# A change to a kernel

A Trainium2 kernel in raw Bass for eight cores. Each change is traced through the code before it is run; then its result is given, and at the end why.

## The inputs

From the reference program:

~~~python
D_MODEL = 2048
BATCH = 4
SEQ = 2048
DEPTH = 1
DEC_BATCH = 128
DEC_SEQ = 4
PAST_LEN = 16384
D_MIX = D_MODEL
D_POOL = D_MIX // 2
D_SSM = D_MIX - D_POOL
POOL_WINDOWS = (2, 4, 8, 16)
N_POOL_GROUPS = len(POOL_WINDOWS)
POOL_GROUP_DIM = D_POOL // N_POOL_GROUPS
POOL_BUF = max(POOL_WINDOWS) - 1
SSM_GROUP_CH = 16
N_SSM_GROUPS = D_SSM // SSM_GROUP_CH
SSM_STATE = 64
N_MEM = 256
N_XHEADS = 4
XHEAD_DIM = D_MODEL // N_XHEADS
D_FF = 5632
CONV_W = 3
CONV_BUF = CONV_W - 1
ALPHA = (2.0 * DEPTH) ** 0.25
BETA = (8.0 * DEPTH) ** -0.25
LN_EPS = 1e-5
~~~

## The kernel

This version passes the check below. Parts that the changes do not touch are left out, as marked.

~~~python
import numpy as np
import contextlib
import concourse.bass as bass
import concourse.mybir as mybir
from concourse.bass_utils import run_bass_kernel_spmd
F32 = mybir.dt.float32
BF16 = mybir.dt.bfloat16
AF = mybir.ActivationFunctionType
ALU = mybir.AluOpType
AX = mybir.AxisListType
NCORES = 8
D = 2048
KC = 16
DP = 1024
G = 64
NST = 64
CH = 16
DFF = 5632
FC = 44
# ... lines 20 to 36 left out
NPW = 48
# ... lines 38 to 44 left out
OFF_UUP = 100352
OFF_BT = 104640
# ... lines 47 to 49 left out
OFF_E = 139520
OFF_XOWN = 165888
OFF_XT = 172288
OFF_LNT = 192800
# ... lines 54 to 57 left out
B_BF = 6
class Signals:
# ... lines 60 to 67 left out
    def up(self, name, key, by=1):
        s = self.sem(name)
        self.count[name] += by
        self.table[name, key] = self.count[name]
        return s, by
    def dma(self, name, key):
        return self.up(name, key, 16)
    def at(self, name, key):
        return self.sem(name), (1 if self.known is None else self.known[name, key])
# ... lines 77 to 84 left out
        self.bank, self.before, self.after, self.level, self.turn = [], [], [], {}, 0
# ... lines 86 to 93 left out
def build_program(nc, sig, io):
    def din(name, shape):
        io["ins"][name] = nc.dram_tensor(name, list(shape), F32, kind="ExternalInput").ap()
        return io["ins"][name]
    def dout(name, shape):
        return nc.dram_tensor(name, list(shape), F32, kind="ExternalOutput").ap()
    def sb(name, shape, dt, off):
        nbytes = int(np.prod(shape[1:])) * (2 if dt == BF16 else 4)
        assert off % 32 == 0 and off + nbytes <= SB_END, (name, off, nbytes)
        return nc.alloc_sbuf_tensor_at(name, list(shape), dt, offset=SB_BASE + off).ap()
    xp = din("xp", [8, 128, KC, 128])
    xo = din("xo", [8, 128, KC, 128])
# ... lines 106 to 113 stand in the diff
    ssm_in.update({n: din(n, [128, 32, CH]) for n in ("bre", "bim", "cre", "cim")})
    mvals = din("mvals", [128, NPW])
    cst_bf = din("cst_bf", [128, 320])
    dskT = din("dskT", [128, G])
    h0_d = din("h0", [128, 2, 32, 16])
    w_glu = din("w_glu", [2, 128, 8, 512])
    b_glu = din("b_glu", [128, 8])
    xr = din("xr", [128, KC, NCOL])
    w_out = din("w_out", [8, 128, KC, 256])
    ones_d = din("ones_bf", [128, 128])
    ln_d = {n: din(n, [128, KC]) for n in ("ln1_g", "ln1_b", "ln2_g", "ln2_b", "ln3_g", "ln3_b")}
    memT = din("memT", [128, KC, NMEM])
    w_k = din("w_k", [8, 128, KC, 256])
    w_v = din("w_v", [8, 128, KC, 256])
    w_q = din("w_q", [8, 128, KC, 256])
    w_o = din("w_o", [8, 128, KC, 256])
    kTs = din("kTs", [16, 128, KC, NMEM])
    vs = din("vs", [16, 128, 2, D])
    w_gate = din("w_gate", [22, 128, KC, 256])
# ... lines 133 to 142 stand in the diff
    p_mem_v = dout("p_mem_v", [2, 128, D])
    p_conv = dout("p_conv", [128, FC, 2])
    s_conv = dout("s_conv", [128, FC, 16, 2])
    yT = dout("yT", [128, KC, NCOL])
    PS = [nc.alloc_psum_tensor("psb%d" % i, [128, 512], F32).ap() for i in range(6)]
    PSBF = [nc.alloc_psum_tensor("psbf%d" % i, [128, 1024], BF16).ap() for i in range(2)]
    Xre = sb("Xre", [128, 32, 8, CH], BF16, 0)
    Xim = sb("Xim", [128, 32, 8, CH], BF16, 8192)
    Yre = sb("Yre", [128, 32, 17, CH], BF16, OFF_Y)
    Yim = sb("YimN", [128, 32, 17, CH], BF16, OFF_Y + 17408)
    A = [sb("A%d" % i, [128, 32, NPW], F32, OFF_Y + 6144 * i) for i in range(4)]
    PWre = sb("PWre", [128, 32, NPW], F32, 51200)
    PWim = sb("PWim", [128, 32, NPW], F32, 57344)
    UT = sb("UT", [128, G, 2, K1], BF16, OFF_UT)
    sm, o = {}, OFF_UT
    for n in ("bre", "bim", "cre", "cim", "BBre", "BBim", "ncim"):
        sm[n] = sb("sm_" + n, [128, 32, CH], F32, o); o += 2048
# ... lines 160 to 162 left out
    UUP = sb("UUP", [128, G, 8, CH], BF16, OFF_UUP)
    UUO = sb("UUO", [128, G, 8, CH], BF16, OFF_UUO)
    XPRE = [sb("XPRE%d" % i, [128, KC, 128], BF16, OFF_UUO + 4096 * i) for i in range(4)]
    WIS = [sb("WIS%d" % i, [128, KC, 512], BF16, OFF_WIS + 16384 * i) for i in range(2)]
    XOWN = sb("XOWN", [128, 8, KC, 128], BF16, OFF_XOWN)
    o = OFF_MISC
    XSH = sb("XSH", [128, KC, 96], BF16, o)
# ... lines 170 to 199 stand in the diff
    H0 = sb("H0", [128, 2, 32, 16], F32, o); o += 4096
# ... lines 201 to 206 stand in the diff
    o += 4096
    TMP = [sb("TMP%d" % par, [128, 2, 128], F32, o + 1024 * par) for par in range(2)]
    Z2 = sb("Z2", [MR, 8, 16, 8, CH], BF16, 161792)
# ... lines 210 to 213 left out
    BT = sb("BTt", [128, KC, NCOL], BF16, OFF_BT)
# ... lines 215 to 219 left out
    MT = sb("MT", [128, KC, NMEM], BF16, OFF_BT)
    STG = [sb("STG%d" % i, [128, 256], F32, OFF_BT + 8192 + 2048 * i) for i in range(2)]
# ... lines 222 to 227 left out
    GS = sb("GS", [128, 16, 6], F32, o); o += 384
    AS = sb("AS", [128, 16, 4], F32, o); o += 256
    CW = sb("CW", [128, FC, 4], F32, o); o += 704
    FL = sb("FL", [128, 1], F32, o)
    SCV = sb("SCV", [128, FC, 16, 2], F32, OFF_LNT)
    PCV = sb("PCV", [128, FC, 2], F32, OFF_LNT + 5632)
    SL = sb("SL", [128, NCOL], BF16, OFF_LNT + 5632 + 352)
    UE = [sb("UE%d" % i, [128, NCOL], BF16, OFF_LNT + 8768 + 2208 * i) for i in range(2)]
    ACTG = [sb("ACTG%d" % i, [128, 8, NCOL], BF16, OFF_BT + 17440 * i) for i in range(2)]
# ... lines 237 to 240 left out
    t_us = [tiles.new() for _ in range(2)]
    TR_ORDER = [("p", i) for i in range(8)] + [("o", i) for i in range(8)] + [("s", i) for i in range(2)]
    t_tr = {k: tiles.new(B_BF + i % 2) for i, k in enumerate(TR_ORDER)}
    t_p = {m: (tiles.new(), tiles.new(), tiles.new(drains=2)) for m in range(8)}
# ... lines 245 to 252 left out
        for g2 in (2 * q, 2 * q + 1):
# ... lines 254 to 292 left out
    def n_f(gi):
        return 8 if gi < NGRP - 1 else FC - 8 * (NGRP - 1)
# ... lines 295 to 305 left out
    before = tiles.before
# ... lines 307 to 309 left out
    def full(t):
        return sig.sem("tile_full"), t + 1
# ... lines 312 to 317 left out
        return sig.up("bank%d_drained" % tiles.bank[t], t)
    def drained(t, n=None):
        v = tiles.after[t] if n is None else before[t] + n
# ... lines 321 to 331 stand in the diff
        w_free[key] = last_in.get(slot)
        last_in[slot] = last_tile
        w_view[key] = buf[:, 0:kcw * ncols].rearrange("p (k n) -> p k n", n=ncols)
    for m in range(8):
        plan_load("ip", m, ("ip", m), KC, 128, t_p[m][2])
    j = 0
    for b in range(2):
        plan_load("main", j, ("glu", b), 8, 512, t_glu[4 * b + 3][2]); j += 1
    for b in range(8):
        plan_load("main", j, ("out", b), KC, 256, t_out[2 * b + 1][2]); j += 1
    for b in range(8):
        plan_load("main", j, ("k", b), KC, 256, t_k[2 * b + 1]); j += 1
    for b in range(8):
        plan_load("main", j, ("v", b), KC, 256, t_v[b, 1]); j += 1
    for b in range(8):
        plan_load("main", j, ("q", b), KC, 256, t_q[2 * b + 1][2]); j += 1
    for q in range(16):
        i_last = 36 + 4 * q + 3
        plan_load("main", j, ("sk", q), KC, NMEM, t_s[i_last]); j += 1
        plan_load("main", j, ("sv", q), 2, D, t_o[i_last]); j += 1
    for b in range(8):
        plan_load("main", j, ("wo", b), KC, 256, t_wo[2 * b + 1][2]); j += 1
    last_in["3a"] = last_in["3b"] = last_in[3]
    for b in range(22):
        plan_load("gu", 2 * b, ("g", b), KC, 256, t_g[2 * b + 1][2])
        plan_load("gu", 2 * b + 1, ("u", b), KC, 256, t_up[2 * b + 1][2])
    j = 0
    for gi in range(NGRP):
        for nb in range(8):
            plan_load("dn", j, ("d", gi, nb), n_f(gi), 256, t_dn[gi, 2 * nb + 1][2]); j += 1
# ... lines 362 to 366 left out
    def pe_program(pe):
# ... lines 368 to 380 left out
        for half in range(2):
            t = t_us[half]
# ... lines 383 to 387 left out
        pe.wait_ge(*drained(t_u["o", 1, 7]))
        for src, i in TR_ORDER:
            t = t_tr[src, i]
# ... lines 391 to 398 stand in the diff
            else:
                U = UUP if src == "p" else UUO
# ... lines 401 to 403 left out
        for m in range(8):
            W = w_view["ip", m]
            pe.wait_ge(*w_ready(("ip", m)))
            ta, tb, tc = t_p[m]
            for t in t_p[m]:
# ... lines 409 to 418 left out
        def stage_a1(q):
            for par in range(2):
                pe.wait_ge(*free(t_b[q, par]))
            for gi in range(2):
                g2 = 2 * q + gi
                pe.wait_ge(*sig.at("d4", g2))
                for part, Xt in ((0, Xre), (1, Xim)):
                    for par in range(2):
                        ins = pe.matmul(out=bank(t_b[q, par])[:, gi * 256:(gi + 1) * 256], lhsT=sc_view(Xt[prow[par], g2, :, :]),
                                        rhs=D4[g2 % 4][prow[par], 4 * part:4 * part + 4, :].rearrange("p a n -> p (a n)"),
# ... lines 429 to 447 left out
        for i in (("o", 6), ("o", 7), ("s", 0), ("s", 1)):
            pe.wait_ge(*drained(t_tr[i]))
# ... lines 450 to 453 left out
        pe.wait_ge(*sig.at("wpl", 0))
        for m in range(8):
            g = m // 2
            if m % 2 == 0:
                pe.wait_ge(*sig.at("pt_done", 2 * g + 1))
# ... lines 459 to 466 left out
        def stage_a2(q):
            for par in range(2):
                pe.wait_ge(*free(t_t[q, par]))
            for gi in range(2):
                g2 = 2 * q + gi
# ... lines 472 to 477 left out
        def stage_b2(q):
# ... lines 479 to 485 left out
            for gi in range(2):
                g2 = 2 * q + gi
# ... lines 488 to 655 left out
    def evacuate(eng, is_act, out, src):
        if is_act:
            return eng.activation(out=out, in_=src, func=AF.Copy)
        return eng.tensor_copy(out=out, in_=src)
    def tr_copies(eng, me):
        eng.wait_ge(*sig.at("table_step", "last_y"))
        for n, (src, i) in enumerate(TR_ORDER):
            if (n % 2 == 0) != (me == "act"):
                continue
            t = t_tr[src, i]
# ... lines 666 to 672 left out
    def act_program(act):
# ... lines 674 to 681 left out
        for src, half, s8 in U_ORDER:
# ... lines 683 to 685 left out
            act.activation(out=U[:, 32 * half:32 * half + 32, s8, :], in_=bank(t).rearrange("p (g c) -> p g c", c=CH),
                           func=AF.Copy).then_inc(*drain(t))
        for half in range(2):
            t = t_us[half]
            act.wait_ge(*full(t))
            act.activation(out=UUs4[:, 32 * half:32 * half + 32, :], in_=bank(t)[0:64, :].rearrange("p (g c) -> p g c", c=CH),
                           func=AF.Copy).then_inc(*drain(t))
        tr_copies(act, "act")
        act.wait_ge(*sig.at("e_zero", 1))
        for m in range(8):
            ta, tb, _ = t_p[m]
            e0 = E[m % 2]
# ... lines 698 to 706 stand in the diff
                act.wait_ge(*full(t))
                act.activation(out=BCT[q % 2][par].rearrange("p g t n -> p (g t n)"), in_=bank(t), func=AF.Copy).then_inc(*drain(t))
        bct_copies(0)
        for q in range(16):
            if q + 1 < 16:
                bct_copies(q + 1)
            for g2 in (2 * q, 2 * q + 1):
                t = t_sp[g2]
                act.wait_ge(*full(t))
# ... lines 716 to 721 stand in the diff
                act.activation(out=ABT[:, m, c0:c1], in_=bank(t)[:, 0:c1 - c0], func=AF.Copy, scale=PSC[:, m:m + 1]).then_inc(*drain(t))
        def t_copies(q):
            for par in range(2):
                t = t_t[q, par]
                act.wait_ge(*drained(t, 1))
                act.activation(out=TDO[q % 2][par][:, :, 128:256], in_=bank(t).rearrange("p (g n) -> p g n", g=2)[:, :, 128:256],
                               func=AF.Copy).then_inc(*drain(t))
        t_copies(0)
        for q in range(16):
            if q + 1 < 16:
                t_copies(q + 1)
            for par in range(2):
# ... lines 734 to 736 left out
                act.activation(out=zv, in_=bank(t)[0:MR, :].rearrange("p (g j c) -> p g j c", g=2, c=CH),
                               func=AF.Gelu_apprx_tanh).then_inc(*drain(t))
        for m in range(8):
            t = t_z[m, 0]
            act.wait_ge(*full(t))
            act.activation(out=ZT[:, m, 0:512].rearrange("p (j k) -> p j k", k=64),
                           in_=bank(t)[:, 0:8 * ZR].rearrange("p (j k) -> p j k", k=ZR)[:, :, 1:65], func=AF.Copy).then_inc(*drain(t))
# ... lines 744 to 753 left out
        def layer_norm(i, grid):
# ... lines 755 to 759 left out
            if i == 2:
                act.wait_ge(*sig.at("scv", 0))
                act.wait_ge(*sig.at("pcv", 0))
            inv = 1.0 / D
            for b, (c0, c1) in enumerate(BLOCKS):
# ... lines 765 to 767 left out
                act.activation(out=p1[:, 0:n], in_=p1[:, 0:n], func=AF.Copy, scale=inv).then_inc(*drain(s1[b]))
# ... lines 769 to 773 left out
            for kc in range(KC):
                TMPS = LNT[2] if kc % 2 == 0 else LNT[0]
                act.wait_ge(*drained(s2[2], 2 + kc))
                act.activation(out=RT[:, kc, :], in_=TMPS, func=AF.Identity, scale=GB[i][:, 0, kc:kc + 1],
                               bias=GB[i][:, 1, kc:kc + 1]).then_inc(*sig.up("ln_out_a", (i, kc)))
        act.wait_ge(*full(t_out[15][2]))
        layer_norm(0, t_out)
        for mo in range(16):
            t = t_k[mo]
            act.wait_ge(*full(t))
            act.activation(out=KT[:, mo, :], in_=bank(t)[:, 0:NMEM], func=AF.Copy).then_inc(*drain(t))
        for blk in range(8):
            for mt in range(2):
                t = t_v[blk, mt]
                act.wait_ge(*full(t))
                act.activation(out=VV[:, mt, blk * 256:(blk + 1) * 256], in_=bank(t)[:, 0:256], func=AF.Copy).then_inc(*drain(t))
        act.wait_ge(*sig.at("stg0", 15))
        act.wait_ge(*sig.at("stg1", 15))
        for mo in range(16):
            for t, (c0, c1) in zip(t_q[mo], BLOCKS):
                act.wait_ge(*full(t))
                act.activation(out=QT[:, mo, c0:c1], in_=bank(t)[:, 0:c1 - c0], func=AF.Copy, scale=SCALE).then_inc(*drain(t))
        for i in range(NA + 2):
# ... lines 797 to 804 left out
            if 0 <= i - 2 < NA:
# ... lines 806 to 812 left out
                act.activation(out=dst, in_=bank(t)[:, 0:512].rearrange("p (d k) -> p d k", d=4)[:, :, 0:n],
                               func=AF.Copy).then_inc(*drain(t))
        act.wait_ge(*full(t_wo[15][2]))
        layer_norm(1, t_wo)
        act.wait_ge(*sig.at("ln_out_a", (1, KC - 1)))
# ... lines 818 to 820 left out
        for f in range(FC):
# ... lines 822 to 824 left out
            if f >= 2:
                act.wait_ge(*sig.at("conv_t", (f - 2, "w0")))
            act.activation(out=ge[:, 0:364], in_=bank(ta)[:, 0:364], func=AF.Copy).then_inc(*drain(ta))
            act.wait_ge(*full(tb))
            act.activation(out=ge[:, 364:728], in_=bank(tb)[:, 0:364], func=AF.Copy).then_inc(*drain(tb))
            act.wait_ge(*full(tc))
            act.activation(out=ge[:, 728:C_SMP], in_=bank(tc)[:, 0:C_SMP - 728], func=AF.Copy).then_inc(*drain(tc))
            act.wait_ge(*full(t_up[f][0]))
            if f >= 2:
                act.wait_ge(*sig.at("act_g", f - 2))
            act.activation(out=ue[:, 0:364], in_=bank(t_up[f][0])[:, 0:364], func=AF.Copy).then_inc(*drain(t_up[f][0]))
# ... lines 836 to 842 stand in the diff
                act.wait_ge(*sig.at("silu", (f - 1, 0)))
            act.wait_ge(*sig.at("ge_halo", f))
            act.activation(out=CA, in_=ge[:, 0:C_SMP], func=AF.Identity, scale=w2, bias=bb).then_inc(*sig.up("conv_a", f))
            act.activation(out=AS, in_=GS[:, :, 2:6], func=AF.Identity, scale=w2, bias=bb).then_inc(*sig.up("conv_as", f))
            act.wait_ge(*sig.at("conv_t", (f, "w0")))
# ... lines 848 to 850 left out
            act.wait_ge(*sig.at("conv_t", (f, "s0")))
# ... lines 852 to 855 left out
    def dve_program(dve):
# ... lines 857 to 870 left out
        bi = MV.unsqueeze(1).to_broadcast([128, 32, NPW])
        tt(A[0], bc(sm["th"], NPW), bi, ALU.mult)
        step(tt(A[1], bc(sm["a"], NPW), bi, ALU.mult), "mag")
# ... lines 874 to 899 left out
        t1 = T[0][:, 0:512].rearrange("p (g c) -> p g c", c=CH)
        t2 = T[1][:, 0:512].rearrange("p (g c) -> p g c", c=CH)
        tt(t1, bc(sm["kre"], CH), sm["bre"], ALU.mult)
        step(tt(t2, bc(sm["kim"], CH), sm["bim"], ALU.mult))
        step(tt(sm["BBre"], t1, t2, ALU.subtract))
        tt(t1, bc(sm["kre"], CH), sm["bim"], ALU.mult)
        step(tt(t2, bc(sm["kim"], CH), sm["bre"], ALU.mult))
        step(tt(sm["BBim"], t1, t2, ALU.add))
        step(ts(sm["ncim"], sm["cim"], -1.0, ALU.mult))
        def powers_times(h, ns, i0, pairs, last):
            gs = slice(8 * h, 8 * h + 8)
            v1 = T[0][:, 0:8 * ns * CH].rearrange("p (g s c) -> p g s c", s=ns, c=CH)
            v2 = T[1][:, 0:8 * ns * CH].rearrange("p (g s c) -> p g s c", s=ns, c=CH)
            pre = PWre[:, gs, i0:i0 + ns].unsqueeze(3).to_broadcast([128, 8, ns, CH])
            pim = PWim[:, gs, i0:i0 + ns].unsqueeze(3).to_broadcast([128, 8, ns, CH])
            bs = lambda v: v[:, gs, :].unsqueeze(2).to_broadcast([128, 8, ns, CH])
# ... lines 916 to 924 left out
        for m in range(8):
            _, _, tc = t_p[m]
            nst = m // 2 + 1
            e0, es0 = E[m % 2], Es[m % 2]
            dve.wait_ge(*full(tc))
# ... lines 930 to 936 stand in the diff
            dve.tensor_copy(out=PPS[:, m, :], in_=e0[:, 1:16, 65]).then_inc(*sig.up("pps", m))
# ... lines 938 to 944 stand in the diff
            rw = 1.0 / float(1 << nst)
            dve.wait_ge(*sig.at("sum_" + me, (m, nst - 1, 1)))
            if m == 0:
                dve.wait_ge(*sig.at("invc", 0))
            def sub(out, a, e):
                return dve.scalar_tensor_tensor(out=out, in0=a, scalar=rw, in1=e, op0=ALU.mult, op1=ALU.subtract)
            sub(PT[:, m, 0:896].rearrange("p (s k) -> p s k", k=64), cur[:, 0:14, 2:66], e0[:, 0:14, 2:66])
# ... lines 952 to 958 stand in the diff
                              op=ALU.subtract).then_inc(*sig.up("pt_done", m))
        for hf in range(2):
# ... lines 961 to 963 left out
            dve.wait_ge(*(sig.at("hb", (0, 8)) if hf else sig.at("pt_done", 7)))
# ... lines 965 to 1038 left out
        def layer_norm(i, grid):
# ... lines 1040 to 1061 left out
            for kc in range(KC):
                TMPS = LNT[2] if kc % 2 == 0 else LNT[0]
                if kc >= 2:
                    dve.wait_ge(*sig.at("ln_out_a", (i, kc - 2)))
# ... lines 1066 to 1110 left out
        def stt(out, in0, sc, in1):
            return dve.scalar_tensor_tensor(out=out, in0=in0, scalar=sc, in1=in1, op0=ALU.mult, op1=ALU.add)
        dve.wait_ge(*sig.at("ln_out_a", (1, KC - 1)))
        dve.wait_ge(*sig.at("cw", 0))
        def conv(gi):
            for f in range(8 * gi, 8 * gi + n_f(gi)):
                tc = t_g[f][2]
                ge, ue = GE[f % 2], UE[f % 2]
                dve.wait_ge(*full(tc))
# ... lines 1120 to 1125 stand in the diff
                for t, (c0, c1) in list(zip(t_up[f], BLOCKS))[1:]:
                    dve.wait_ge(*full(t))
                    dve.tensor_copy(out=ue[:, c0:c1], in_=bank(t)[:, 0:c1 - c0]).then_inc(*drain(t))
# ... lines 1129 to 1135 left out
                stt(ca_end, pair(ge, 832, 65)[:, :, 0:64], w1, ca_end).then_inc(*sig.up("conv_t", (f, "w1")))
                dve.wait_ge(*sig.at("conv_t", (f, "w1")))
                stt(CA[:, 128:896], ge[:, 0:768], w0, CA[:, 128:896])
                ca_two = pair(CA, 0, 64)
# ... lines 1140 to 1146 stand in the diff
                dve.wait_ge(*sig.at("silu", (f, 1)))
                dve.wait_ge(*drained(t_up[f][0]))
                dve.wait_ge(*drained(t_up[f][2]))
# ... lines 1150 to 1167 left out
    def pool_sums(eng, me, m):
        cur, curs, ci = E[m % 2], Es[m % 2], m % 2
        base = 4 if me == "pool" else 2
        for st in range(m // 2 + 1):
            d = 1 << st
            ni = base if ci != base else base + 1
            nx, nxs = E[ni], Es[ni]
            if st:
                eng.wait_ge(*sig.at("sum_" + me, (m, st - 1, 0)))
            eng.tensor_tensor(out=nx[:, d:16, :], in0=cur[:, d:16, :], in1=cur[:, 0:16 - d, :], op=ALU.add)
            eng.tensor_tensor(out=nx[:, 0:d, 1:66], in0=cur[:, 0:d, 1:66], in1=cur[:, 16 - d:16, 0:65],
# ... lines 1179 to 1183 left out
            cur, curs, ci = nx, nxs, ni
# ... lines 1185 to 1211 left out
    def pool_program(pool):
        def load(key, src):
            if w_free[key] is not None:
                pool.wait_ge(*full(w_free[key]))
            pool.dma_start(out=w_view[key], in_=src, max_dma_last_dim=8192).then_inc(*sig.dma(w_slot[key], key))
        tt = lambda out, a, b, op: pool.tensor_tensor(out=out, in0=a, in1=b, op=op)
        pool.dma_start(out=XPRE[0], in_=xp[0], max_dma_last_dim=8192).then_inc(*sig.dma("xp0", 0))
        pool.dma_start(out=WIS[0], in_=w_in_s[0], max_dma_last_dim=8192).then_inc(*sig.dma("wis0", 0))
        for s8 in range(1, 4):
            pool.dma_start(out=XPRE[s8], in_=xp[s8], max_dma_last_dim=8192).then_inc(*sig.dma("xp%d" % s8, s8))
        pool.dma_start(out=WIS[1], in_=w_in_s[1], max_dma_last_dim=8192).then_inc(*sig.dma("wis1", 0))
        pool.dma_start(out=CST, in_=cst_bf).then_inc(*sig.dma("cst", 0))
        pool.dma_start(out=ONES, in_=ones_d).then_inc(*sig.dma("ones", 0))
# ... lines 1225 to 1235 left out
        for s8 in range(4, 8):
            pool.wait_ge(*full(t_u["p", 1, s8 - 4]))
            pool.dma_start(out=XPRE[s8 % 4], in_=xp[s8], max_dma_last_dim=8192).then_inc(*sig.dma("xp%d" % (s8 % 4), s8))
        for s8 in range(8):
            pool.dma_start(out=XOWN[:, s8], in_=xo[s8], max_dma_last_dim=8192).then_inc(*sig.dma("xo%d" % s8, 0))
        pool.dma_start(out=XSH, in_=xsh, max_dma_last_dim=8192).then_inc(*sig.dma("xsh", 0))
        load(("ip", 0), w_in_p[0])
# ... lines 1243 to 1279 stand in the diff
            if g2 >= 4:
# ... lines 1281 to 1286 stand in the diff
            hstep_n[0] += 1
            ins.then_inc(*sig.up("h0_step", k))
            pool.wait_ge(*sig.at("h0_step", k))
# ... lines 1290 to 1302 left out
        hstep(tt(H0, H0, SP[:, :, :, 128:K1].rearrange("p g r k -> p r g k"), ALU.add), "out")
        pool.wait_ge(*sig.at("hb", (1, 8)))
        CP = [t.rearrange("p g k -> p (g k)")[:, 0:480].rearrange("p (g b k) -> p g b k", b=4, k=15) for t in TQ]
# ... lines 1306 to 1313 stand in the diff
        load(("glu", 1), w_glu[1])
        pool.wait_ge(*full(t_z[7, 1]))
        for b in range(8):
            load(("out", b), w_out[b])
# ... lines 1318 to 1331 left out
        pool.dma_start(out=MT, in_=memT, max_dma_last_dim=8192).then_inc(*sig.dma("mem", 0))
        for b in range(8):
            load(("k", b), w_k[b])
        for b in range(8):
            load(("v", b), w_v[b])
        for b in range(8):
            load(("q", b), w_q[b])
        for q in range(16):
            load(("sk", q), kTs[q])
            load(("sv", q), vs[q])
        for b in range(8):
            load(("wo", b), w_o[b])
        layer_norm(1, t_wo)
        pool.wait_ge(*full(t_ln[1][1][2]))
        def gate_up(gi):
            for b in range(4 * gi, 4 * gi + n_f(gi) // 2):
                if b == 0:
                    load(("g", 0), w_gate[0])
                load(("u", b), w_up[b])
                if b + 1 < 22:
                    load(("g", b + 1), w_gate[b + 1])
        def down(gi):
            for nb in range(8):
                load(("d", gi, nb), w_down[gi, nb][:, 0:n_f(gi), :])
# ... lines 1356 to 1361 left out
    def sp_program(sp):
        for n in ("lstep", "lre", "lim"):
            sp.dma_start(out=sm[n], in_=ssm_in[n]).then_inc(*sig.dma("ld_" + n, 0))
        sp.dma_start(out=MV, in_=mvals).then_inc(*sig.dma("mv", 0))
        for n in ("bre", "bim", "cre", "cim"):
            sp.dma_start(out=sm[n], in_=ssm_in[n]).then_inc(*sig.dma("ld_" + n, 0))
        sp.dma_start(out=DSK, in_=dskT).then_inc(*sig.dma("dsk", 0))
        sp.dma_start(out=PSC, in_=pscale).then_inc(*sig.dma("psc", 0))
        sp.dma_start(out=BG, in_=b_glu).then_inc(*sig.dma("bglu", 0))
        for i in range(3):
            sp.dma_start(out=GB[i][:, 0, :], in_=ln_d["ln%d_g" % (i + 1)]).then_inc(*sig.dma("gb%d" % i, 0))
# ... lines 1373 to 1390 stand in the diff
        sp.dma_start(out=H0, in_=h0_d).then_inc(*sig.dma("h0", 0))
        sp.wait_ge(*sig.at("hb", (1, 8)))
        sp.dma_start(out=p_ssm, in_=HB[:, 8, :, :]).then_inc(*sig.dma("p_ssm", 0))
        sp.wait_ge(*sig.at("h0_step", "out"))
        sp.dma_start(out=s_ssm, in_=H0).then_inc(*sig.dma("s_ssm", 0))
        sp.wait_ge(*full(t_y[15, 1]))
        for q in range(4):
            sp.dma_start(out=RT[:, 4 * q:4 * q + 4, :], in_=xr[:, 4 * q:4 * q + 4, :]).then_inc(*sig.dma("xr%d" % q, 0))
        for mo in range(16):
            sp.wait_ge(*drained(t_k[mo]))
            sp.dma_start(out=p_mem_k[mo], in_=STG[mo % 2]).then_inc(*sig.dma("stg%d" % (mo % 2), mo // 2))
        for blk in range(8):
            for mt in range(2):
                sp.wait_ge(*drained(t_v[blk, mt]))
                sp.dma_start(out=p_mem_v[mt, :, blk * 256:(blk + 1) * 256],
                             in_=STG[mt]).then_inc(*sig.dma("stg%d" % mt, 8 + blk))
# ... lines 1407 to 1416 stand in the diff
        sp.dma_start(out=s_conv, in_=SCV).then_inc(*sig.dma("scv", 0))
# ... lines 1418 to 1424 stand in the diff
        def _(e):
            pe_program(e)
# ... lines 1427 to 1438 left out
def _tile_w(w, ncols):
    K, N = w.shape
    return np.ascontiguousarray(w.reshape(K // 128, 128, N // ncols, ncols).transpose(2, 1, 0, 3))
def _fm(v, nch):
    return np.ascontiguousarray(v.reshape(nch, 128).T)
def prep_shared(inp):
    sh = {}
    w_in = inp["w_in"][0]
    sh["w_in_p"] = _tile_w(w_in[:, :DP], 128)
    sh["w_in_s"] = _tile_w(w_in[:, DP:], 512)
    sh["w_pool"] = np.ascontiguousarray(inp["w_pool"][0].reshape(4, 2, 128, 256).transpose(0, 2, 1, 3))
    sh["pscale"] = _fm(inp["pool_scale"][0], 8)
    return sh
def _tokens(x):
    return np.ascontiguousarray(x.reshape(64, 2, 8, KC, 128).transpose(2, 4, 3, 1, 0).reshape(8, 128, KC, 128))
def prep_core(inp, c):
# ... lines 1455 to 1459 left out
    xs = inp["x_sample"][16 * c:16 * c + 16]
    smp = xs.transpose(2, 1, 0).reshape(KC, 128, NSMP)
# ... lines 1462 to 1471 stand in the diff
    return d
def prep_shared_ssm(inp):
    sh = {}
    pl = lambda a: np.ascontiguousarray(a.reshape(32, 2, 64, *a.shape[2:]).transpose(1, 2, 0, *range(3, a.ndim + 1))
                                        .reshape(128, 32, *a.shape[2:]))
    lre, lim = inp["lambda_re"][0], inp["lambda_im"][0]
    sh["lre"], sh["lim"] = pl(lre), pl(lim)
    sh["lstep"] = pl(np.broadcast_to(inp["log_step"][0][:, None], (G, NST)))
# ... lines 1480 to 1482 left out
    mv = np.concatenate([-np.arange(16), np.arange(17), 16 * np.arange(2, 17)]).astype(np.float32)
    sh["mvals"] = np.ascontiguousarray(np.broadcast_to(mv[None], (128, NPW)))
    ident = np.eye(128, dtype=np.float32)
    sidx = np.arange(128) // 16
    mask = (sidx[None, :] >= sidx[:, None]).astype(np.float32)
    i64 = np.concatenate([np.eye(64, dtype=np.float32)] * 2, 0)
    sh["cst_bf"] = np.ascontiguousarray(np.concatenate([ident, mask, i64], 1))
    dsk = inp["d_skip"][0].reshape(G, CH)
    sh["dskT"] = np.ascontiguousarray(np.tile(dsk.T, (8, 1)))
    return sh
def prep_core_ssm(inp, c):
    d = {}
    pl = lambda a: a.reshape(32, 2, 64, 16).transpose(1, 2, 0, 3).reshape(128, 32, 16)
    hre = inp["state_ssm_re"][0, 16 * c:16 * c + 16].transpose(1, 2, 0)
    him = inp["state_ssm_im"][0, 16 * c:16 * c + 16].transpose(1, 2, 0)
    d["h0"] = np.ascontiguousarray(np.stack([pl(hre), pl(him)], 1))
    return d
def prep_shared_rest(inp):
# ... lines 1501 to 1506 left out
    sh["ones_bf"] = np.ones((128, 128), np.float32)
    return sh
def _cols(own, smp, halo):
    F_ = own.shape[1]
    a = own.reshape(64, 16, F_).transpose(1, 0, 2)
    b = smp.transpose(1, 0, 2).reshape(NSMP, F_)
    return np.concatenate([a[0:14].reshape(896, F_), halo[0:1], a[14], halo[1:2], a[15], b], 0).T
def prep_core_rest(inp, c):
# ... lines 1515 to 1517 left out
    halo = xp[NOWN - 2:NOWN] if half == 1 else np.zeros((2, D), np.float32)
    xs = inp["x_sample"][16 * c:16 * c + 16]
    xr = _cols(own, xs, halo)
    d = {"xr": np.ascontiguousarray(xr.reshape(KC, 128, NCOL).transpose(1, 0, 2))}
    return d
def uncols(a):
    a = a.T
    s = np.concatenate([a[0:896].reshape(14, 64, -1), a[None, 897:961], a[None, 962:1026]], 0)
    own = s.transpose(1, 0, 2).reshape(NOWN, -1)
    smp = a[C_SMP:].reshape(4, 16, -1).transpose(1, 0, 2)
# ... lines 1528 to 1533 left out
def prep_core_attn(inp, c):
# ... lines 1535 to 1537 left out
    d["memT"] = np.ascontiguousarray(mem.T.reshape(KC, 128, NMEM).transpose(1, 0, 2))
    ck = inp["cache_mem_k"][0, 16 * c:16 * c + 16].reshape(16, NMEM, D)
    d["kTs"] = np.ascontiguousarray(ck.transpose(0, 2, 1).reshape(16, KC, 128, NMEM).transpose(0, 2, 1, 3))
    cv = inp["cache_mem_v"][0, 16 * c:16 * c + 16].reshape(16, 2, 128, D)
    d["vs"] = np.ascontiguousarray(cv.transpose(0, 2, 1, 3))
    return d
def prep_shared_ffn(inp):
# ... lines 1545 to 1547 left out
    wd = inp["w_down"][0].reshape(FC, 128, 8, 256)
    wdp = np.zeros((NGRP * 8, 128, 8, 256), np.float32)
    wdp[:FC] = wd
    sh["w_down"] = np.ascontiguousarray(wdp.reshape(NGRP, 8, 128, 8, 256).transpose(0, 3, 2, 1, 4))
    cw = np.concatenate([inp["conv_w"][0], inp["conv_b"][0][None]], 0)
    sh["convw"] = np.ascontiguousarray(cw.reshape(4, FC, 128).transpose(2, 1, 0))
    return sh
# ... lines 1555 to 1561 stand in the diff
def build_once(known):
    nc = bass.Bass("TRN2", target_bir_lowering=False)
    io = {"ins": {}}
    with contextlib.ExitStack() as stack:
        sig = Signals(nc, stack, known)
# ... lines 1567 to 1574 left out
def kernel(**inputs):
# ... lines 1576 to 1581 left out
    for c in range(NCORES):
# ... lines 1583 to 1585 left out
        in_maps.append({k: np.ascontiguousarray(v, dtype=np.float32) for k, v in d.items() if k in ins})
    res = run_bass_kernel_spmd(nc, in_maps, core_ids=list(range(NCORES))).results
    B, S = 4, 2048
    y_p = np.zeros((B, S, D), np.float32)
    y_s = np.zeros((128, 4, D), np.float32)
    p_pool = np.zeros((1, B, 15, DP), np.float32)
    p_re = np.zeros((1, B, G, NST), np.float32)
    p_im = np.zeros((1, B, G, NST), np.float32)
    p_conv = np.zeros((1, B, 2, DFF), np.float32)
    p_mk = np.zeros((1, B, NMEM, NH, HD), np.float32)
    p_mv = np.zeros((1, B, NMEM, NH, HD), np.float32)
    s_pool = np.zeros((1, 128, 15, DP), np.float32)
    s_re = np.zeros((1, 128, G, NST), np.float32)
    s_im = np.zeros((1, 128, G, NST), np.float32)
    s_conv = np.zeros((1, 128, 2, DFF), np.float32)
    for c in range(NCORES):
        o = {k: np.asarray(v) for k, v in res[c].items()}
        b, half = c // 2, c % 2
        yT = o["yT"].transpose(1, 0, 2).reshape(D, NCOL)
        own, smp = uncols(yT)
# ... lines 1606 to 1612 stand in the diff
        s_conv[0, qs] = o["s_conv"].transpose(2, 3, 1, 0).reshape(16, 2, DFF)
        if half == 1:
            p_pool[0, b] = o["p_pool"].transpose(2, 1, 0).reshape(15, DP)
            ps_ = o["p_ssm"].reshape(2, 64, 2, 32)
            p_re[0, b] = ps_[:, :, 0].transpose(2, 0, 1).reshape(G, NST)
            p_im[0, b] = ps_[:, :, 1].transpose(2, 0, 1).reshape(G, NST)
            p_conv[0, b] = o["p_conv"].transpose(2, 1, 0).reshape(2, DFF)
            p_mk[0, b] = o["p_mem_kT"].reshape(D, NMEM).T.reshape(NMEM, NH, HD)
            p_mv[0, b] = o["p_mem_v"].reshape(NMEM, D).reshape(NMEM, NH, HD)
    return (y_p, y_s, p_pool, p_re, p_im, p_conv, p_mk, p_mv, s_pool, s_re, s_im, s_conv)
~~~

## The check

Each version is built for the chip and then run in the instruction-level simulator with its race detector on. The run must end, and the outputs must be finite and agree with the reference within bounds. A version can fail by a data race, a semaphore race, a deadlock, NaN or inf, wrong values, a read of memory that it has not written, or a refusal by the build. The simulator fills memory that was never written with NaN and refuses most reads of bytes that still belong to an earlier tile.

## Change 1, to the kernel above

~~~diff
--- before.py
+++ after.py
@@ -106,8 +106,8 @@
     xsh = din("xsh", [128, KC, 96])
     w_in_s = din("w_in_s", [2, 128, KC, 512])
     w_in_p = din("w_in_p", [8, 128, KC, 128])
-    poolT = din("poolT", [8, 128, 16, 15])
-    invc = din("invc", [128, 8, 16])
+    poolT = din("poolT", [128, 8, 16, 15])
+    invc = din("invc", [128, 4, 16])
     w_pool = din("w_pool", [4, 128, 2, 256])
     pscale = din("pscale", [128, 8])
     ssm_in = {n: din(n, [128, 32]) for n in ("lre", "lim", "lstep")}
@@ -133,10 +133,10 @@
     w_up = din("w_up", [22, 128, KC, 256])
     w_down = din("w_down", [NGRP, 8, 128, 8, 256])
     convw = din("convw", [128, FC, 4])
-    convT = din("convT", [FC, 128, 16, 2])
+    convT = din("convT", [128, FC, 16, 2])
     flag = din("flag", [128, 1])
     p_pool = dout("p_pool", [128, 8, 15])
-    s_pool = dout("s_pool", [8, 128, 16, 15])
+    s_pool = dout("s_pool", [128, 8, 16, 15])
     p_ssm = dout("p_ssm", [128, 2, 32])
     s_ssm = dout("s_ssm", [128, 2, 32, 16])
     p_mem_k = dout("p_mem_kT", [KC, 128, NMEM])
@@ -170,30 +170,32 @@
     HB = sb("HB", [128, 9, 2, 32], F32, o); o += 3072
     DSK = sb("DSK", [128, G], F32, o); o += 256
     COEF = sb("COEF", [128, 32, 8], F32, o); o += 1024
-    MV = sb("MV", [128, NPW], F32, o); o += 192
     PSC = sb("PSC", [128, 8], F32, o); o += 32
     UUs4 = sb("UUs4", [64, G, CH], BF16, o)
     SG = [sb("SG%d" % i, [128, 512], BF16, o + 1024 * i) for i in range(2)]
     D4 = [sb("D4%d" % i, [128, 8, 64], BF16, o + 1024 * i) for i in range(2)]
-    D4 += [sb("D4%d" % i, [128, 8, 64], BF16, 112832 + 1024 * (i - 2)) for i in range(2, 4)]
+    D4 += [sb("D4%d" % i, [128, 8, 64], BF16, OFF_UUP + 1024 * (i - 2)) for i in range(2, 4)]
     o += 2048
     BCT = [[sb("BCT%d%d" % (i, par), [128, 2, 2, 128], BF16, o + 2048 * i + 1024 * par) for par in range(2)] for i in range(2)]
-    WIP = [sb("WIP%d" % i, [128, KC, 128], BF16, (o, 104640, 108736)[i]) for i in range(3)]
+    WIP = [sb("WIP%d" % i, [128, KC, 128], BF16, (o, OFF_BT)[i]) for i in range(2)]
     o += 4096
     PPS = sb("PPS", [128, 8, 15], F32, o); o += 480
     L16 = sb("L16", [128, 4, 32], F32, o); o += 512
     L256 = sb("L256", [128, 4, 32], F32, o); o += 512
     BG = sb("BGLU", [128, 8], F32, o); o += 32
+    MV = sb("MV", [128, NPW], F32, o)
+    INVC = sb("INVC", [128, 4, 16], F32, o); o += 256
     assert o <= 211072
     CST = sb("CST", [128, 320], BF16, 211072)
     IDB, MASK, I64R = CST[:, 0:128], CST[:, 128:256], CST[:, 256:320]
+    UUsQ = sb("UUsQ", [16, 4, G, CH], BF16, OFF_E)
     UUs = sb("UUs", [16, G, 4, CH], BF16, OFF_E + 2 * 4224)
-    E = [sb("E%d" % i, [128, 16, 66], F32, OFF_E + i * 4224 if i < 4 else 112832 + (i - 4) * 4224) for i in range(6)]
-    o = OFF_E + 4 * 4224
-    Es = [sb("Es%d" % i, [128, 16, 19], F32, o + i * 1216 if i < 4 else 161792 + (i - 4) * 1216) for i in range(6)]
-    INVC = sb("INVC", [128, 8, 16], F32, o + 4 * 1216)
+    o = OFF_BT + 4096
+    PH = sb("PH", [128, 8, 16, 15], F32, o); o += 7680
+    E = [sb("E%d" % i, [128, 16, 66], F32, (OFF_E, OFF_E + 4224, OFF_E + 8448, OFF_E + 12672, o, OFF_UUP)[i]) for i in range(6)]
+    o += 4224
+    Es = [sb("Es%d" % i, [128, 16, 19], F32, OFF_E + 16896 + i * 1216 if i < 5 else o) for i in range(6)]
     PT = sb("PT", [128, 8, NCOL], BF16, OFF_BT + 8 * NCOL * 2)
-    WPL = sb("WPL", [128, 4, 2, 256], BF16, OFF_UUP)
     ABT = sb("ABT", [128, KC, NCOL], BF16, OFF_BT)
     SP = sb("SP", [128, 32, 2, K1], F32, 161792)
     o = OFF_E
@@ -201,6 +203,7 @@
     TQ = [sb("TQ%d" % i, [128, 32, 16], F32, o + 2048 * i) for i in range(3)]; o += 6144
     TS = [sb("TS%d" % i, [128, 2, 16, 8], F32, o + 1024 * i) for i in range(2)]; o += 2048
     CC = [sb("CC%d" % i, [128, 8, 4, 15], F32, o + 1920 * i) for i in range(2)]; o += 3840
+    WPL = sb("WPL", [128, 4, 2, 256], BF16, o)
     o = OFF_BT + 8 * NCOL * 2
     SBF = sb("SBF", [128, 2, 32, MR], BF16, o); o += 10368
     TDO = [[sb("TDO%d%d" % (i, par), [128, 2, 256], BF16, o + 2048 * i + 1024 * par) for par in range(2)] for i in range(2)]
@@ -321,11 +324,11 @@
         return sig.sem("bank%d_drained" % tiles.bank[t]), v
     w_slot, w_free, w_view, last_in = {}, {}, {}, {}
     def plan_load(ring, i, key, kcw, ncols, last_tile):
-        slot = {"main": i % 4, "gu": i % 3, "dn": "3" + "ab"[i % 2], "ip": "p%d" % (i % 3)}[ring]
+        slot = {"main": i % 4, "gu": i % 3, "dn": "3" + "ab"[i % 2], "ip": "p%d" % (i % 2)}[ring]
         if ring == "dn":
             buf = WS[3][:, 2048 * (i % 2):2048 * (i % 2) + 2048]
         elif ring == "ip":
-            buf = WIP[i % 3].rearrange("p k n -> p (k n)")
+            buf = WIP[i % 2].rearrange("p k n -> p (k n)")
         else:
             buf = WS[slot]
         w_slot[key] = "ws%s_loaded" % slot
@@ -391,8 +394,7 @@
             if before[t]:
                 pe.wait_ge(*free(t))
             if src == "s":
-                for q in range(4):
-                    pe.wait_ge(*sig.at("uus%d" % q, 0))
+                pe.wait_ge(*sig.at("uus_turned", 0))
                 for k in range(32):
                     ins = pe.transpose(out=bank(t)[64:128, k * 16:(k + 1) * 16], in_=sc_view(UUs[:, 32 * i + k, :, :]),
                                        identity=IDB[0:16, 0:16])
@@ -698,9 +700,15 @@
             act.wait_ge(*full(ta))
             if m >= 2:
                 act.wait_ge(*sig.at("pt_done", m - 2))
+            else:
+                act.wait_ge(*sig.at("hist", 0))
+            act.activation(out=Es[m % 2][:, :, 0:15], in_=PH[:, m], func=AF.Copy).then_inc(*sig.up("es_hist", m))
             act.activation(out=e0[:, 0:8, 2:66], in_=bank(ta).rearrange("p (s k) -> p s k", k=64), func=AF.Copy).then_inc(*drain(ta))
             act.wait_ge(*full(tb))
             act.activation(out=e0[:, 8:16, 2:66], in_=bank(tb).rearrange("p (s k) -> p s k", k=64), func=AF.Copy).then_inc(*drain(tb))
+            act.wait_ge(*drained(t_p[m][2]))
+            act.wait_ge(*sig.at("es_hist", m))
+            act.activation(out=PH[:, m], in_=Es[m % 2][:, :, 4:19], func=AF.Copy).then_inc(*sig.up("es_rolled", m))
         def bct_copies(q):
             for par in range(2):
                 t = t_b[q, par]
@@ -716,6 +724,7 @@
                 act.activation(out=SP[:, g2, :, :], in_=bank(t)[:, 0:2 * K1].rearrange("p (r k) -> p r k", r=2),
                                func=AF.Copy).then_inc(*drain(t))
         act.wait_ge(*sig.at("psc", 0))
+        act.wait_ge(*sig.at("spool", 0))
         for m in range(8):
             for t, (c0, c1) in zip(t_wp[m], BLOCKS):
                 act.wait_ge(*full(t))
@@ -836,7 +845,7 @@
             act.wait_ge(*drained(tc, 1))
             act.activation(out=ge[:, 896:C_SMP:65], in_=ge[:, 896:C_SMP:65], func=AF.Copy, scale=FL[:, 0:1]).then_inc(*sig.up("ge_halo", f))
             act.activation(out=PCV[:, f, :], in_=ge[:, 960:C_SMP:65], func=AF.Copy).then_inc(*sig.up("pcv_done", f))
-            act.wait_ge(*drained(tc, 2))
+            act.wait_ge(*drained(tc))
             act.activation(out=SCV[:, f, :, :], in_=GS[:, :, 4:6], func=AF.Copy).then_inc(*sig.up("scv_done", f))
             w0, w1, w2, bb = (CW[:, f, jj:jj + 1] for jj in range(4))
             if f >= 1:
@@ -930,7 +939,7 @@
             dve.wait_ge(*sig.at("e_zero", 2))
             if m >= 2:
                 dve.wait_ge(*sig.at("pt_done", m - 2))
-                dve.wait_ge(*sig.at("spool%d" % (m % 2), m - 2))
+                dve.wait_ge(*sig.at("es_rolled", m - 2))
             dve.tensor_copy(out=e0[:, :, 0:2], in_=bank(tc)[:, 64:96].rearrange("p (s k) -> p s k", k=2)).then_inc(*drain(tc))
             dve.tensor_copy(out=es0[:, :, 15:19], in_=smp_iq(bank(tc)[:, 0:64])).then_inc(*drain(tc))
             dve.wait_ge(*drained(t_p[m][1]))
@@ -938,7 +947,7 @@
             me, base = ("pool", 4) if m in POOL_M else ("dve", 2)
             if me == "dve":
                 dve.wait_ge(*drained(tc))
-                dve.wait_ge(*sig.at("pool_hist%d" % (m % 2), m))
+                dve.wait_ge(*sig.at("es_hist", m))
                 pool_sums(dve, "dve", m)
             ci = base if nst % 2 == 1 else base + 1
             cur, curs = E[ci], Es[ci]
@@ -952,7 +961,7 @@
             sub(PT[:, m, 896:C_SMP].rearrange("p (s k) -> p s k", k=65), cur[:, 14:16, 1:66], e0[:, 14:16, 1:66])
             sub(PT[:, m, C_SMP:NCOL].rearrange("p (i q) -> p q i", q=16), curs[:, :, 15:19], es0[:, :, 15:19])
             tmpc = curs[:, :, 0]
-            dve.tensor_tensor(out=tmpc, in0=cur[:, :, 2], in1=INVC[:, m, :], op=ALU.mult).then_inc(*sig.up("first_sum", m))
+            dve.tensor_tensor(out=tmpc, in0=cur[:, :, 2], in1=INVC[:, m // 2, :], op=ALU.mult).then_inc(*sig.up("first_sum", m))
             dve.wait_ge(*sig.at("first_sum", m))
             dve.tensor_tensor(out=PT[:, m, 0:896:64], in0=tmpc[:, 0:14], in1=e0[:, 0:14, 2], op=ALU.subtract)
             dve.tensor_tensor(out=PT[:, m, 897:C_SMP:65], in0=tmpc[:, 14:16], in1=e0[:, 14:16, 2],
@@ -1120,6 +1129,9 @@
                 dve.wait_ge(*drained(tc, 1))
                 if f >= 1:
                     dve.wait_ge(*sig.at("conv_as", f - 1))
+                if f == 0:
+                    dve.wait_ge(*sig.at("conv_hist", 0))
+                dve.tensor_copy(out=GS[:, :, 0:2], in_=SCV[:, f, :, :])
                 dve.tensor_copy(out=GS[:, :, 2:6], in_=smp_iq(bank(tc)[:, 298:362])).then_inc(*drain(tc))
                 if f >= 2:
                     dve.wait_ge(*sig.at("act_g", f - 2))
@@ -1140,7 +1152,7 @@
                 stt(ca_two, pair(ge, 896, 65)[:, :, 0:64], w0, ca_two)
                 stt(ca_end, pair(ge, 768, 64), w0, ca_end).then_inc(*sig.up("conv_t", (f, "w0")))
                 dve.wait_ge(*sig.at("conv_as", f))
-                dve.wait_ge(*sig.at("conv_hist", f))
+                dve.wait_ge(*drained(tc))
                 stt(AS, GS[:, :, 1:5], w1, AS).then_inc(*sig.up("conv_t", (f, "s1")))
                 dve.wait_ge(*sig.at("conv_t", (f, "s1")))
                 stt(AS, GS[:, :, 0:4], w0, AS).then_inc(*sig.up("conv_t", (f, "s0")))
@@ -1243,37 +1255,36 @@
         pool.wait_ge(*sig.at("table_step", "last_y"))
         pool.memset(UT[:, :, 0, 128:K1], 0.0).then_inc(*sig.up("ut_zero", 0))
         pool.memset(UT[0:64, :, 1, 128:K1], 0.0).then_inc(*sig.up("ut_zero", 1))
-        pool.wait_ge(*full(t_us[1]))
-        for i in (0, 1, 4, 5):
+        for i in range(4):
+            pool.wait_ge(*sig.at("uus%d" % i, 0))
+        pool.tensor_copy(out=UUs, in_=UUsQ.rearrange("p i g c -> p g i c")).then_inc(*sig.up("uus_turned", 0))
+        pool.wait_ge(*sig.at("uus_turned", 0))
+        for i in (0, 1):
             pool.memset(Es[i], 0.0)
         for i in (0, 1):
             ins = pool.memset(E[i], 0.0)
         ins.then_inc(*sig.up("e_zero", 1))
-        pool.wait_ge(*full(t_tr["p", 7]))
+        pool.wait_ge(*full(t_tr["o", 7]))
         load(("ip", 1), w_in_p[1])
-        load(("ip", 2), w_in_p[2])
-        pool.dma_start(out=WPL, in_=w_pool.rearrange("b p k n -> p b k n")).then_inc(*sig.dma("wpl", 0))
         pool.wait_ge(*full(t_tr["s", 1]))
-        for i in (2, 3):
+        for i in (2, 3, 4, 5):
             pool.memset(Es[i], 0.0)
         for i in (2, 3, 4, 5):
             ins = pool.memset(E[i], 0.0)
         ins.then_inc(*sig.up("e_zero", 2))
         for m in range(8):
-            if 2 < m + 2 < 8:
-                load(("ip", m + 2), w_in_p[m + 2])
+            if 1 < m + 1 < 8:
+                load(("ip", m + 1), w_in_p[m + 1])
             if m in POOL_M:
                 pool.wait_ge(*sig.at("e_zero", 2))
                 pool.wait_ge(*drained(t_p[m][1]))
                 pool.wait_ge(*drained(t_p[m][2]))
-                pool.wait_ge(*sig.at("pool_hist%d" % (m % 2), m))
+                pool.wait_ge(*sig.at("es_hist", m))
                 if m > 1:
                     pool.wait_ge(*sig.at("pt_done", m - 2))
                 pool_sums(pool, "pool", m)
         pool.wait_ge(*sig.at("l_mats", 0))
         pool.wait_ge(*sig.at("cst", 0))
-        for i in range(4):
-            pool.wait_ge(*sig.at("uus%d" % i, 0))
         for g2 in range(32):
             if g2 == 2:
                 pool.wait_ge(*sig.at("pt_done", POOL_M[-1]))
@@ -1281,6 +1292,10 @@
                 pool.wait_ge(*full(t_b[(g2 - 4) // 2, 1]))
             tt(D4[g2 % 4], COEF[:, g2, :].unsqueeze(2).to_broadcast([128, 8, 64]),
                I64R.unsqueeze(1).to_broadcast([128, 8, 64]), ALU.mult).then_inc(*sig.up("d4", g2))
+            if g2 == 6:
+                pool.wait_ge(*sig.at("pt_done", 7))
+                pool.wait_ge(*sig.at("es_rolled", 7))
+                pool.dma_start(out=WPL, in_=w_pool.rearrange("b p k n -> p b k n")).then_inc(*sig.dma("wpl", 0))
         hstep_n = [0]
         def hstep(ins, key=None):
             k = key or hstep_n[0]
@@ -1306,8 +1321,6 @@
         for gr in range(4):
             states(pool, "pool", 1, CP, gr)
         pool.wait_ge(*sig.at("s_ssm", 0))
-        pool.wait_ge(*sig.at("spool0", 6))
-        pool.wait_ge(*sig.at("spool1", 7))
         pool.wait_ge(*sig.at("sbf_im", 3))
         pool.wait_ge(*sig.at("sbf_re", 3))
         load(("glu", 0), w_glu[0])
@@ -1373,18 +1386,12 @@
             sp.dma_start(out=GB[i][:, 1, :], in_=ln_d["ln%d_b" % (i + 1)]).then_inc(*sig.dma("gb%d" % i, 1))
         sp.wait_ge(*drained(t_us[1]))
         for i in range(4):
-            sp.dma_start(out=UUs[:, :, i, :], in_=UUs4[16 * i:16 * i + 16, :, :]).then_inc(*sig.dma("uus%d" % i, 0))
+            sp.dma_start(out=UUsQ[:, i, :, :], in_=UUs4[16 * i:16 * i + 16, :, :]).then_inc(*sig.dma("uus%d" % i, 0))
         sp.dma_start(out=INVC, in_=invc).then_inc(*sig.dma("invc", 0))
-        sp.wait_ge(*sig.at("e_zero", 1))
-        for m in range(8):
-            es0 = Es[m % 2]
-            if m >= 2:
-                sp.wait_ge(*sig.at("pt_done", m - 2))
-                sp.wait_ge(*sig.at("spool%d" % (m % 2), m - 2))
-            sp.dma_start(out=es0[:, :, 0:15], in_=poolT[m]).then_inc(*sig.dma("pool_hist%d" % (m % 2), m))
-            sp.wait_ge(*sig.at("pool_hist%d" % (m % 2), m))
-            sp.wait_ge(*drained(t_p[m][2]))
-            sp.dma_start(out=s_pool[m], in_=es0[:, :, 4:19]).then_inc(*sig.dma("spool%d" % (m % 2), m))
+        sp.wait_ge(*full(t_tr["o", 7]))
+        sp.dma_start(out=PH, in_=poolT).then_inc(*sig.dma("hist", 0))
+        sp.wait_ge(*sig.at("es_rolled", 7))
+        sp.dma_start(out=s_pool, in_=PH).then_inc(*sig.dma("spool", 0))
         sp.wait_ge(*sig.at("pps", 7))
         sp.dma_start(out=p_pool, in_=PPS).then_inc(*sig.dma("ppool", 0))
         sp.wait_ge(*sig.at("pt_done", 7))
@@ -1407,10 +1414,8 @@
         sp.wait_ge(*sig.at("ln_out_p", (1, KC - 1)))
         sp.dma_start(out=CW, in_=convw).then_inc(*sig.dma("cw", 0))
         sp.dma_start(out=FL, in_=flag).then_inc(*sig.dma("fl", 0))
-        for f in range(FC):
-            if f:
-                sp.wait_ge(*sig.at("conv_t", (f - 1, "s0")))
-            sp.dma_start(out=GS[:, :, 0:2], in_=convT[f]).then_inc(*sig.dma("conv_hist", f))
+        sp.wait_ge(*sig.at("ln_out_a", (1, KC - 1)))
+        sp.dma_start(out=SCV, in_=convT).then_inc(*sig.dma("conv_hist", 0))
         sp.wait_ge(*sig.at("pcv_done", FC - 1))
         sp.dma_start(out=p_conv, in_=PCV).then_inc(*sig.dma("pcv", 0))
         sp.wait_ge(*sig.at("scv_done", FC - 1))
@@ -1418,7 +1423,7 @@
         for q in range(4):
             sp.wait_ge(*sig.at("ln_out_a", (2, 4 * q + 3)))
             sp.dma_start(out=yT[:, 4 * q:4 * q + 4, :], in_=RT[:, 4 * q:4 * q + 4, :]).then_inc(*sig.dma("yT%d" % q, 0))
-        for n in ("spool0", "spool1", "ppool", "p_ssm", "s_ssm", "stg0", "stg1", "pcv", "scv", "yT0", "yT1", "yT2", "yT3"):
+        for n in ("spool", "ppool", "p_ssm", "s_ssm", "stg0", "stg1", "pcv", "scv", "yT0", "yT1", "yT2", "yT3"):
             sp.wait_ge(*sig.total(n))
     with nc.Block() as block:
         @block.tensor
@@ -1462,10 +1467,10 @@
     halo = pre[NOWN - 32:].reshape(2, 16, D).transpose(2, 1, 0).reshape(KC, 128, 32)
     d["xsh"] = np.ascontiguousarray(np.concatenate([smp, halo], 2).transpose(1, 0, 2))
     sp = inp["state_pool"][0, 16 * c:16 * c + 16]
-    d["poolT"] = np.ascontiguousarray(sp.transpose(2, 0, 1).reshape(8, 128, 16, 15))
-    invc = np.zeros((128, 8, 16), np.float32)
-    for m in range(8):
-        w = 2 << (m // 2)
+    d["poolT"] = np.ascontiguousarray(sp.transpose(2, 0, 1).reshape(8, 128, 16, 15).transpose(1, 0, 2, 3))
+    invc = np.zeros((128, 4, 16), np.float32)
+    for m in range(4):
+        w = 2 << m
         for s in range(16):
             invc[:, m, s] = 1.0 / (min(s + 1, w) if half == 0 else w)
     d["invc"] = invc
@@ -1555,7 +1560,7 @@
 def prep_core_ffn(inp, c):
     d = {}
     sc = inp["state_conv"][0, 16 * c:16 * c + 16]
-    d["convT"] = np.ascontiguousarray(sc.transpose(2, 0, 1).reshape(FC, 128, 16, 2))
+    d["convT"] = np.ascontiguousarray(sc.transpose(2, 0, 1).reshape(FC, 128, 16, 2).transpose(1, 0, 2, 3))
     d["flag"] = np.full((128, 1), float(c % 2), np.float32)
     return d
 _BUILT = {}
@@ -1606,7 +1611,7 @@
         y_p[b, half * NOWN:(half + 1) * NOWN] = own
         y_s[16 * c:16 * c + 16] = smp
         qs = slice(16 * c, 16 * c + 16)
-        s_pool[0, qs] = o["s_pool"].transpose(2, 3, 0, 1).reshape(16, 15, DP)
+        s_pool[0, qs] = o["s_pool"].transpose(2, 3, 1, 0).reshape(16, 15, DP)
         ss = o["s_ssm"].reshape(2, 64, 2, 32, 16)
         s_re[0, qs] = ss[:, :, 0].transpose(3, 2, 0, 1).reshape(16, G, NST)
         s_im[0, qs] = ss[:, :, 1].transpose(3, 2, 0, 1).reshape(16, G, NST)
~~~

### Trace

1. Hunks in order:
 - DRAM: `poolT`, `convT` and `s_pool` become partition-major; `invc` becomes [128,4,16].
 - SBUF: `MV` moves to the end of the misc block and shares bytes with `INVC`. `D4[2..3]` go to `OFF_UUP`, `WIP` shrinks to two, `UUsQ` and `PH` are new, `E[4..5]` and `Es[4..5]` move, and `WPL` moves behind `CC`.
 - `plan_load`: "ip" slots become i%2.
 - PE: the "s" transposes wait on `uus_turned`.
 - ACT: copies `PH` to `Es` (`es_hist`) and `Es` to `PH` (`es_rolled`), waits on `spool` before `ABT`, and uses `drained(tc)` before `SCV`.
 - DVE: waits on `es_rolled` and `es_hist`, uses `INVC[:, m // 2, :]`, and copies `SCV` into `GS[:, :, 0:2]`.
 - Pool: the `UUs` turn, reordered memsets and loads, a late `WPL` load, and dropped `spool0/1` waits.
 - SP: one history load, one `s_pool` store, one `convT` load.
 - Host: matching layouts.

2. Addresses. NCOL = 14·64 + 2·65 + 64 = 1090, so `PT` starts at 104640 + 17440 = 122080. `WIP[1]` is 104640..108736, `PH` (8·16·15·4 = 7680) is 108736..116416, `E[4]` ends at 120640 and `Es[5]` at 121856, below `PT`. `E[5]` is 100352..104576, below `OFF_BT`. `Es[0..4]` is 156416..162496. New tenants overlap only dead or ordered bytes if the next steps hold.

3. Misc block. `MV` gives up 192 bytes and `INVC` adds 256, so the block grows from 12256 to 12320 against `assert o <= 211072`. `OFF_MISC` is left out. If the block begins at `SP`'s end (161792 + 36864 = 198656, with K1 = 144), it ends at 210976. The printed lines do not prove the base, but they show no refusal.

4. `MV` under `INVC`: can SP's `invc` load overwrite `MV` before DVE reads it? DVE reads it for `A[0]` and `A[1]`, the latter signalling "mag". SP loads after `drained(t_us[1])`, an ACT drain. ACT's table functions must come before `tr_copies`, which waits for `last_y`; the only unseen room is before the U loop, so an ACT wait on "mag" there precedes the `t_us` copies. The consumer itself is left out, so this rests partly on structure. DVE's first read of `INVC` waits on `invc`.

5. `UUs`. SP writes `UUsQ` (139520..147712) after `drained(t_us[1])`, the condition the old `UUs` DMAs had. Pool waits on uus0..3 and copies to `UUs` (147968..156160). The copy keeps partitions 0..15, bf16, with three free dims, SBUF to SBUF: legal for GpSimd. Pool waits on `uus_turned` before clearing `E[0..1]`, which end at exactly 147968. `E[2..3]` are cleared after `full(t_tr["s", 1])`. The four waits removed before `D4` now stand earlier on the same queue, so `D4[0..1]` over `UUs4` stays ordered.

6. `PH` and `UUP`. SP loads `PH` after `full(t_tr["o", 7])`; "p" and "o" transposes come earlier in PE's order, and the Trainium skill's TensorE page says matmuls complete in program order. `load(("ip", 1))` carries the same wait, and `E[4]`, `E[5]`, `Es[5]` are cleared after the "s" transposes. No reader of `UUP` or `UUO` remains.

7. History loop.
 - m=0: ACT has `e_zero` 1 (`Es[0..1]` cleared) and `hist`; it writes `Es[0][0:15]`, fills `e0`, then waits for both drains of tc and `es_hist` before rewriting `PH[:,0]` from 4:19.
 - m=2: ACT waits for `pt_done` 0, so sums have finished reading `Es[0]`; DVE waits for `es_rolled` 0 before writing columns 15:19.
 - m=7 repeats with 5.
 DVE and Pool sums both wait for `es_hist`. Is there a cycle? ACT at m needs DVE's tc drain at m, which needs `pt_done` m-2, `es_rolled` m-2 and, at first, `e_zero` 2. None needs ACT's later work.

8. Two `WIP` slots. Loads of ip0 and ip1 precede the loop. At m=1 Pool loads ip2 after `full(t_p[0][2])`; at m=6 it loads ip7 after t_p[5]. Each load stands before the sums of the same m, so PE can reach m+1. Later, `BCT` over `WIP[0]` follows tiles after the last projection.

9. `D4[2]` over `E[5]`: `pt_done` of `POOL_M[-1]` is waited for at g2==2. `SP` over `Es[4]`: ACT calls `bct_copies(1)` before the first `SP` write, and that tile needs `d4` 2 and 3, hence the same `pt_done`.

10. `WPL`. `H0` 4096, `TQ` 6144, `TS` 2048 and `CC` 3840 put it at 155648..159744, over `E[3]` and `Es[0..2]`. Its load waits for `pt_done` 7 and `es_rolled` 7, ending DVE, Pool and ACT use. PE still waits on `wpl`.

11. Dropped `spool0/1` waits: can the next weight loads hit `WPL` while PE reads it? `WS` offsets are left out. If the four slots of 8192 start at `OFF_E`, slot 1 (`glu` 1) reaches 155904 and overlaps the first 256 bytes, group 0's weights. Pool first waits on `sbf_im` and `sbf_re`. `SBF` (10368 bytes from 122080) lies on `PT` m=0..4, so its final writes must follow PE's reads of `PT` m=4, after group 0 in PE order. Slot 2 comes after `full(t_z[7, 1])`. That dependency covers the overlap.

12. `PH` end of life. SP stores it after `es_rolled` 7; ACT waits for `spool` before `ABT` rows 0..7 cover 104640..122080. DRAM shapes match: [128,8,16,15] on the device, `transpose(2, 3, 1, 0)` on the host. `invc` row m//2 holds w = 2<<(m//2), as before.

13. Conv. `SCV` is loaded after `ln_out_p` and `ln_out_a` (1,15), when LN scratch is dead. DVE waits for `conv_hist` at f=0, copies `SCV[:, f]` into `GS[0:2]`, then `GS[2:6]` with the drain. ACT overwrites `SCV[:, f]` only after `drained(tc)`, which follows that copy on the in-order DVE queue. The s1 operation also waits for `drained(tc)`, closing its read of `GS`. At f=1, `conv_as` 0 follows ACT's read of `GS[4:6]`, and the old reads of `GS[0:2]` are DVE's own earlier instructions, covered by its wait on `silu` (0, 1), which comes after ACT's wait for `conv_t` (0, "s0"). `drained(tc)` equals count 2 if tc has the two printed drains; its definition is left out.

14. Forecast. No fault is established on the printed lines. The riskiest new access is `INVC` over `MV`, closed by `drained(t_us[1])` behind ACT's table work. Next is `WPL` near the weight slots, closed by the `sbf` waits. The unseen misc base is the remaining doubt. A pass is expected.

Verdict before the run: it passes the check (chance of passing: 77 in 100).

### Result

The version passed the check. It also gave the right result on a Trainium2 chip.

## Why change 1 passed

A near version failed with a data race:

~~~text
RaceCondition: Single-core race (core 0)
READ(Es0_115) without proper synchronization with prior op WRITE(Es0_115) which is Activation instruction #48, but this READ is only synchronized with Activation instructions through #46.
Prior Instruction I-15349 : ACT Activation out=[dt.float32@Es0_115_set:[[304, 128], [19, 16], [1, 15]]] in=[dt.float32@PH_108_set:[[1920, 128], [1, 240]], 0, 1, 0] func=ActivationFunctionType.Copy  update:S[es_hist]++1
Current Instruction I-15354 : ACT Activation out=[dt.float32@PH_108_set:[[1920, 128], [1, 240]]] in=[dt.float32@Es0_115_set+4:[[304, 128], [19, 16], [1, 15]], 0, 1, 0] func=ActivationFunctionType.Copy  update:S[es_rolled]++1
~~~

From that version to this one (the hunks that bear on the fault; 8 others are left out):

~~~diff
--- before.py
+++ after.py
@@ -708,4 +708,5 @@
             act.activation(out=e0[:, 8:16, 2:66], in_=bank(tb).rearrange("p (s k) -> p s k", k=64), func=AF.Copy).then_inc(*drain(tb))
             act.wait_ge(*drained(t_p[m][2]))
+            act.wait_ge(*sig.at("es_hist", m))
             act.activation(out=PH[:, m], in_=Es[m % 2][:, :, 4:19], func=AF.Copy).then_inc(*sig.up("es_rolled", m))
         def bct_copies(q):
~~~

The likeliest place to break was ACT's `PH`/`Es` round trip. One activation writes `Es[m % 2][:, :, 0:15]` and signals `es_hist`; a later one on the same engine reads `Es[m % 2][:, :, 4:19]`, so columns 4 to 14 pass from one ACT instruction to another. This version puts `act.wait_ge(*sig.at("es_hist", m))` before the second.

The near version lacked that line, and the message names the pair: I-15349 writes `Es0` and updates `es_hist`; I-15354 reads it from column 4 and updates `es_rolled`. The read was covered only through Activation instruction #46, while the write is #48. The wait left directly before the read, `drained(t_p[m][2])`, counts DVE's drains of tc, which cover columns 15 to 18 and say nothing of the history copy.

The deciding rule comes from the message: issue order on one engine does not order a read after a write, so such a pair needs a wait or an explicit drain. The Trainium skill's VectorE page agrees: it reports that AWS's compiler treats a same-engine read-after-write as needing a semaphore; its stale reads were measured for VectorE operations and for a ScalarE accumulator used as the next scale, not for this pair.

The 8 other hunks between the two versions are not printed, so what they change is not shown here; the message names only this pair of instructions.

The trace in hindsight. Step 7 decided it: it lists "`es_hist` before rewriting `PH[:,0]`", the line whose absence failed, though step 14 ranked `INVC` over `MV` as riskier. Step 4 is false in "the only unseen room is before the U loop": lines 683 to 685 inside that loop are left out as well. The loop precedes the `t_us` copies, so its conclusion stands. The addresses and sizes recount correctly, among them 12256 to 12320 and `WPL` at 155648..159744.

Steps 3, 4, 11 and 13 leaned on left-out lines: the misc base, ACT's table work, the `WS` offsets with PE order, and the drain counts. The pass settles that the space fits and that the simulator found no race there; the chip run gave the right result.

To carry over. When a change makes one engine copy into a buffer and then read it back in a later instruction, check for a wait on the increment of that copy or of a later compute instruction of that engine, or for an explicit drain; a wait on another engine's write to other columns does not cover it unless that engine had waited for the copy.
